# A change to a kernel

A Trainium2 kernel in raw Bass. Each change is traced through the code before it is run; then its result is given, and at the end why.

## The inputs

From the reference program:

~~~python
D_MODEL = 1024
BATCH = 1
SEQ = 256
DEPTH = 1
DEC_BATCH = 8
DEC_SEQ = 1
PAST_LEN = 1024
PAGE_SIZE = 128
ATT_HEADS = 8
ATT_HD = D_MODEL // ATT_HEADS
ATT_W = ATT_HEADS * ATT_HD
ROT_DIM = ATT_HD // 4
ROPE_THETA = 500000.0
MOBA_BLOCK = 256
MOBA_TOPK = 3
Q_BLOCK = 64
ML_HEADS = 4
ML_HD = D_MODEL // ML_HEADS
ML_W = ML_HEADS * ML_HD
ML_CHUNK = 64
EPS = 1e-6
SPLIT_SIZES = (ATT_W, ATT_W, ATT_W, ATT_W, ML_W, ML_W, ML_W, ML_W, ML_W, D_MODEL, D_MODEL, ML_HEADS, ML_HEADS)
PROJ_W = 4 * ATT_W + 5 * ML_W + 2 * D_MODEL + 2 * ML_HEADS
kernel_name = 'moba_mlstm_parallel_hybrid_step'
_drawn_inputs = setup_inputs
def setup_inputs(seed: int = 0) -> dict:
    key = jax.random.key(seed)
    ks = jax.random.split(key, 20)
    n_pages = PAST_LEN // PAGE_SIZE
    n_used = DEC_BATCH * n_pages
    n_pool = (n_used * 5) // 4
    nrm = jax.random.normal
    page_table = jax.random.permutation(ks[0], n_pool)[:n_used].reshape(DEC_BATCH, n_pages).astype(jnp.int32)
    b_gates = jnp.concatenate([0.1 * nrm(ks[1], (DEPTH, ML_HEADS)), 3.0 + 0.5 * nrm(ks[2], (DEPTH, ML_HEADS))], axis=-1)
    return {
        'x_prompt': nrm(ks[3], (BATCH, SEQ, D_MODEL), jnp.float32),
        'x_sample': nrm(ks[4], (DEC_BATCH, DEC_SEQ, D_MODEL), jnp.float32),
        'cache_k': nrm(ks[5], (DEPTH, n_pool, PAGE_SIZE, ATT_HEADS, ATT_HD), jnp.float32),
        'cache_v': nrm(ks[6], (DEPTH, n_pool, PAGE_SIZE, ATT_HEADS, ATT_HD), jnp.float32),
        'page_table': page_table,
        'state_mlstm_C': 0.05 * nrm(ks[7], (DEPTH, DEC_BATCH, ML_HEADS, ML_HD, ML_HD), jnp.float32),
        'state_mlstm_n': 0.1 * nrm(ks[8], (DEPTH, DEC_BATCH, ML_HEADS, ML_HD), jnp.float32),
        'state_mlstm_m': 0.5 * nrm(ks[9], (DEPTH, DEC_BATCH, ML_HEADS), jnp.float32),
        'norm_w': 1.0 + 0.02 * nrm(ks[10], (DEPTH, D_MODEL), jnp.float32),
        'w_in': nrm(ks[11], (DEPTH, D_MODEL, PROJ_W), jnp.float32) * D_MODEL ** -0.5,
        'b_gates': b_gates,
        'q_norm_w': 1.0 + 0.02 * nrm(ks[12], (DEPTH, ATT_HD), jnp.float32),
        'k_norm_w': 1.0 + 0.02 * nrm(ks[13], (DEPTH, ATT_HD), jnp.float32),
        'mh_norm_w': 1.0 + 0.02 * nrm(ks[14], (DEPTH, ML_HD), jnp.float32),
        'w_proj_attn': nrm(ks[15], (DEPTH, ATT_W, D_MODEL), jnp.float32) * ATT_W ** -0.5,
        'w_proj_mlstm': nrm(ks[16], (DEPTH, ML_W, D_MODEL), jnp.float32) * ML_W ** -0.5,
        'w_out': nrm(ks[17], (DEPTH, D_MODEL, D_MODEL), jnp.float32) * D_MODEL ** -0.5,
    }
def setup_inputs(seed=0):
    import zlib
    import numpy as np
    out = dict(_drawn_inputs(seed))
    spreads = {}
    factors = {'cache_k': 3.907,
     'cache_v': 3.163,
     'q_norm_w': 8.0,
     'k_norm_w': 7.568,
     'mh_norm_w': 23.896}
    for name, (base, spread) in spreads.items():
        noise = np.random.default_rng([zlib.crc32(name.encode()), seed]).standard_normal(out[name].shape)
        drawn = base * np.exp(spread * noise) if base else spread * noise
        out[name] = __import__('jax').numpy.asarray(drawn.astype(out[name].dtype))
    for name, factor in factors.items():
        out[name] = (out[name] * factor).astype(out[name].dtype)
    return out
~~~

## The kernel

This version passes the check below. Parts that the changes do not touch are left out, as marked.

~~~python
from contextlib import ExitStack
import numpy as np
import concourse.bass as bass
from concourse import mybir
F32 = mybir.dt.float32
F32R = mybir.dt.float32r
I32 = mybir.dt.int32
ALU = mybir.AluOpType
ACT = mybir.ActivationFunctionType
AX = mybir.AxisListType
ds = bass.ds
P = 128
D = 1024
SEQ = 256
NB = 8
T = SEQ + NB
KC = D // P
HEADS = 8
HD = 128
MH = 4
MHD = 256
EC = MHD // P
# ... lines 23 to 35 left out
GROUPS = [AK, MQ, MK, MV, AV, AZ, MO, MZ]
CHUNKS = 2 * len(GROUPS)
WRAW = 2
WSPLIT = 4
AHEAD = 3
# ... lines 41 to 48 left out
def at(j, per, k, base=0):
    return j * per + (base + k)
class Chain:
# ... lines 52 to 57 left out
    def step(self, ins):
        self.n += 1
        ins.then_inc(self.sem, 1)
def build(nc, a, o):
    ctx = ExitStack()
    with ctx:
# ... lines 64 to 81 left out
        cslot = sb("cslot", [P, CSLOTS, EC, MHD])
# ... lines 83 to 89 left out
        zraw = sb("zraw", [P, 3, 2, T])
        zsig = sb("zsig", [P, 2, 2, T])
        k_nat = sb("k_nat", [P, 2, 256])
        v_nat = sb("v_nat", [P, 2, 256])
        mk_nat = sb("mk_nat", [P, 2, 256])
        mv_nat = sb("mv_nat", [P, 2, 256])
        mks = sb("mks", [NB, MHD])
        mvs = sb("mvs", [NB, MHD])
# ... lines 98 to 101 left out
        nnew = sb("nnew", [1, MHD])
# ... lines 103 to 131 left out
        hs = sb("hs", [NB, MHD])
# ... lines 133 to 136 left out
        wk = [ctx.enter_context(nc.psum_tensor(f"wk{i}", [P, 512], F32)) for i in range(4)]
# ... lines 138 to 155 left out
        ctmp = zsig[:, :, :, :].rearrange("p a c t -> p (a c t)")[:, 0:2 * EC * MHD].rearrange("p (b c e) -> p b c e", b=2, c=EC)
        nso = vT[0:NB, 0, 0:MHD]
        accd = qbc[0:2 * HEADS, 0, :].rearrange("p (h d) -> p h d", h=HEADS)
        gr = zraw[0:MH].rearrange("p a c t -> p (a c) t")
        epi = zraw[:, 0, :, :].rearrange("p c t -> p (c t)")[:, 0:512].rearrange("p (i n) -> p i n", i=8)
# ... lines 161 to 186 left out
        proj, norm_ps, qbc_ps, ktr_ps, mktr_ps, st_ps, bc_ps, mvtr_ps, g_ps, avtr_ps, den_ps, num_ps = (
            sem(n) for n in "proj norm_ps qbc_ps ktr_ps mktr_ps st_ps bc_ps mvtr_ps g_ps avtr_ps den_ps num_ps".split())
        qc_ps, vbc_ps, cn_ps, l_ps, pv_ps, sc_ps, acct_ps, ptr_ps, pvh_ps, hst_ps, mln_ps = (
            sem(n) for n in "qc_ps vbc_ps cn_ps l_ps pv_ps sc_ps acct_ps ptr_ps pvh_ps hst_ps mln_ps".split())
        evac, qbc_ready, rs_ready, w_ready, ctmp_ready, prob_ready, cn_ready, att_exp, sig_ready, pT_ready, sqh_ready, mrs_ready = (
            sem(n) for n in "evac qbc_ready rs_ready w_ready ctmp_ready prob_ready cn_ready att_exp sig_ready pT_ready sqh_ready mrs_ready".split())
        selc_ready, kT_ready, knat_ready, mk_ready, wl_ready, mv_ready, qm_ready, sw_ready, vnat_ready, g_read, mx_ready = (
            sem(n) for n in "selc_ready kT_ready knat_ready mk_ready wl_ready mv_ready qm_ready sw_ready vnat_ready g_read mx_ready".split())
        va_ready, h_ready, pm_ready, c_ready, l_read, accr_ready, smax_ready, acc_ready, p_ready, qc_read, hs_ready, attg_ready, hst_read, hmo_ready, mlg_ready, nso_ready, silu_ready = (
            sem(n) for n in "va_ready h_ready pm_ready c_ready l_read accr_ready smax_ready acc_ready p_ready qc_read hs_ready attg_ready hst_read hmo_ready mlg_ready nso_ready silu_ready".split())
        vhi_ready, vlo_ready, v2_used, plo_ready = sem("vhi_ready"), sem("vlo_ready"), sem("v2_used"), sem("plo_ready")
        table_load, gmax_ready = sem("table_load"), sem("gmax_ready")
        st_k, st_v, st_c, st_n, st_ns, st_misc, st_y = (sem(n) for n in "st_k st_v st_c st_n st_ns st_misc st_y".split())
# ... lines 200 to 206 left out
        def _(sp):
# ... lines 208 to 222 left out
            with sp.Fori(0, JOBS) as j:
                for n, g in enumerate(GROUPS):
                    load_w(4 + n, w_in[:, :, ds(j * 256 + g, 256)], at(j, CHUNKS, 2 * n - 2, HEADS))
            late = [w_in[:, :, GA:GA + D], w_in[:, :, GM:GM + D]]
            late += [a[name][0].rearrange("(k p) n -> p k n", p=P) for name in ("w_proj_attn", "w_proj_mlstm", "w_out")]
            for m, view in enumerate(late):
                for q in range(4):
                    load_w(4 * m + q, view[:, :, q * 256:(q + 1) * 256], at(JOBS, CHUNKS, 2 * (4 * m + q) - 2, HEADS))
# ... lines 231 to 243 left out
            sp.wait_ge(st_k, 16 * (JOBS + 1))
            sp.wait_ge(st_v, 16 * (JOBS + 1))
# ... lines 246 to 252 left out
        def _(pool):
            pool.dma_start(ptab[:, :], a["page_table"].rearrange("(o b) n -> o (b n)", o=1)).then_inc(table_load, 16)
            pool.wait_ge(table_load, 16)
            def page(cache, tile, b, pg, used):
                phys = pool.value_load(ptab[0:1, ds(b * PAGES + pg, 1)], min_val=0, max_val=cache.shape[1] - 1)
                pool.wait_ge(used, at(b, PAGES, pg + 1))
                src = cache[0, ds(phys, 1)].rearrange("o t h d -> t (o h d)")
                return pool.dma_start(tile, src)
            def keys(b, pages):
                for pg in pages:
                    page(a["cache_k"], kpages[:, pg % KSLOTS, :], b, pg, k_used).then_inc(kload[pg % KSLOTS], 16)
            def values(b, pages):
                for pg in pages:
                    page(a["cache_v"], vpages[:, pg % VSLOTS, :], b, pg, vlo_ready).then_inc(vload[pg % VSLOTS], 16)
# ... lines 267 to 274 left out
            def step(j, last):
                b = j * 2
                keys(b, second)
                keys(b + 1, first)
                all_max(j, 0)
                keys(b + 1, second)
                if not last:
                    keys(b + 2, first)
                all_max(j, 1)
                values(b, second)
                values(b + 1, first)
                values(b + 1, second)
                if not last:
                    values(b + 2, first)
            with pool.Fori(0, JOBS - 1) as j:
                step(j, False)
            step(JOBS - 1, True)
        @block.tensor
        def _(pe):
# ... lines 294 to 329 left out
            for h in range(HEADS + 1):
                if h < HEADS:
                    if h == 0:
                        pe.wait_ge(xlo_ready, KC)
                    if h >= 2:
                        pe.wait_ge(evac, h - 1)
                    project(pj[h % 2], h % WSPLIT, xn2, h + 1)
                if h >= 1:
                    g = h - 1
                    pe.wait_ge(evac, g + 1)
# ... lines 340 to 357 left out
            with pe.Fori(0, JOBS) as j:
                def chunk(c):
                    pe.wait_ge(evac, at(j, CHUNKS, c - 1, HEADS))
                    project(pj[c % 2], c % WSPLIT, xn2, at(j, CHUNKS, c + 1, HEADS))
# ... lines 362 to 368 left out
                def block_sums(odd, bank):
                    pe.wait_ge(k_used, at(j, 16, 8 * odd + 8, KSLOTS))
                    mm(bank[:, 0:64], ones_w, sco[:, odd].rearrange("p a h -> p (a h)"), start=True, stop=True).then_inc(g_ps, 1)
                def query_states(bs):
                    for b in bs:
                        pe.wait_ge(cload[b % CSLOTS], at(j, 32, 16 * (b // CSLOTS + 1)))
                        for d in range(EC):
                            last = mm(wk[2][0:NB, 0:MHD], qmask[:, d, b, :], cslot[:, b % CSLOTS, d, :],
                                      start=(b == 0 and d == 0), stop=(b == NB - 1 and d == EC - 1), skip_group_check=True)
                    last.then_inc(qc_ps, 1)
                def value_rows(pair, bank):
                    for i in range(2):
                        last = mm(bank[:, i * MHD:(i + 1) * MHD], ident[0:NB, 2 * pair + i:2 * pair + i + 1].broadcast_to([NB, P]), mvs[:, :], start=True, stop=True)
# ... lines 382 to 385 left out
                def cached_values(odd, pages):
                    pe.wait_ge(accr_ready, at(j, 2, odd + 1))
                    pe.wait_ge(plo_ready, at(j, 2, odd + 1))
                    for pg in pages:
                        for half in range(2):
                            cut = slice(half * 512, (half + 1) * 512)
                            if half == 0:
                                pe.wait_ge(vhi_ready, at(j, 16, 8 * odd + pg + 1))
                            mm(pa[half][0:2 * HEADS, :], prob2[:, odd, pg, :], v2[:, pg % 2, 0, cut], start=(pg == 0), stop=False)
                            if half == 0:
                                pe.wait_ge(vlo_ready, at(j, 16, 8 * odd + pg + 1, VSLOTS))
                            last = mm(pa[half][0:2 * HEADS, :], prob2[:, odd, pg, :], v2[:, pg % 2, 1, cut],
                                      start=False, stop=(pg == PAGES - 1))
                        last.then_inc(v2_used, 1)
# ... lines 400 to 405 left out
                chunk(0)
                chunk(1)
                chunk(2)
                for i in range(2):
                    pe.wait_ge(evac, at(j, CHUNKS, i + 1, HEADS))
                    pe.wait_ge(qbc_ready, at(j, 4, 2 * i + 2))
                    norm_sums(wk[2 * i], wk[2 * i + 1], i, kT[:, i, :])
                chunk(3)
                chunk(4)
# ... lines 415 to 418 left out
                last.then_inc(ktr_ps, 1)
                chunk(5)
                pe.wait_ge(evac, at(j, CHUNKS, 6, HEADS))
# ... lines 422 to 424 left out
                last.then_inc(mktr_ps, 1)
                for i in range(2):
                    last = tr(wk[2][0:NB, i * P:(i + 1) * P], mkT[:, i, SEQ:T], P)
                last.then_inc(mktr_ps, 1)
                chunk(6)
                block_sums(0, wk[3])
                pe.wait_ge(knat_ready, at(j, 1, 1))
                mm(wk[0][:, :], selc[0:MH, 2:3].broadcast_to([MH, P]), rows[:, :, :].rearrange("p a t -> p (a t)"), start=True, stop=True).then_inc(bc_ps, 1)
                chunk(7)
                pe.wait_ge(evac, at(j, CHUNKS, 8, HEADS))
                pe.wait_ge(mk_ready, at(j, 2, 2))
# ... lines 436 to 438 left out
                last.then_inc(mvtr_ps, 1)
                for i in range(2):
                    last = tr(wk[2][0:NB, i * P:(i + 1) * P], rawT[:, i, SEQ:T], P)
                last.then_inc(mvtr_ps, 1)
                chunk(8)
                pe.wait_ge(g_read, at(j, 2, 1))
                for i in range(2):
                    mm(wk[3][:, 0:SEQ], mkT[:, i, 0:P], mqT[:, i, 0:SEQ], start=(i == 0), stop=(i == 1))
                for i in range(2):
                    last = mm(wk[3][:, SEQ:384], mkT[:, i, P:SEQ], mqT[:, i, P:SEQ], start=(i == 0), stop=(i == 1))
                last.then_inc(st_ps, 1)
                chunk(9)
                pe.wait_ge(evac, at(j, CHUNKS, 10, HEADS))
                pe.wait_ge(mv_ready, at(j, 2, 2))
                for t in range(2):
# ... lines 454 to 460 stand in the diff
                mm(wk[3][:, P:SEQ], ones_w, sw[:, SEQ:384], start=False, stop=True).then_inc(den_ps, 1)
                for e in range(EC):
                    mm(wk[0][:, e * SEQ:(e + 1) * SEQ], mv_nat[:, 0, e * P:(e + 1) * P], sw[:, 0:SEQ], start=True, stop=False)
                    last = mm(wk[0][:, e * SEQ + P:(e + 1) * SEQ], mv_nat[:, 1, e * P:(e + 1) * P], sw[:, SEQ:384],
                              start=False, stop=True)
                last.then_inc(num_ps, 1)
# ... lines 467 to 475 stand in the diff
                for d in range(EC):
                    for t in range(2):
                        last = mm(wk[0][:, d * MHD:(d + 1) * MHD], mk_nat[:, t, d * P:(d + 1) * P], va[:, t, :],
                                  start=(t == 0), stop=(t == 1))
                last.then_inc(cn_ps, 1)
                chunk(12)
                pe.wait_ge(ctmp_ready, at(j, 8, 2))
                for t in range(2):
                    col = SEQ - 1 if t == 0 else 383
                    last = mm(wk[1][0:1, 0:MHD], wt[:, col:col + 1], mk_nat[:, t, :], start=(t == 0), stop=(t == 1))
                last.then_inc(cn_ps, 1)
                pe.wait_ge(ctmp_ready, at(j, 8, 4))
                prob_sums(0, wk[3])
                cached_values(0, (0, 1))
                chunk(13)
                pe.wait_ge(cn_ready, at(j, 2, 2))
                prompt_scores(0)
# ... lines 493 to 502 stand in the diff
                        last = mm(wk[2][0:NB, MHD + g:MHD + g + 1], qprod[:, g, d, :], ones[:, 0:1],
                                  start=False, stop=(d == EC - 1), skip_group_check=True)
                last.then_inc(qc_ps, 1)
                cached_values(0, (6, 7))
                for i in range(2):
                    bank = wk[1 + 2 * i]
                    pe.wait_ge(p_ready, at(j, 2, i + 1))
                    tr(bank[:, 0:P], att[:, i, 0:P], P)
                    tr(bank[:, P:SEQ], att[:, i, P:SEQ], P)
                    tr(bank[:, SEQ:384], att[:, i, SEQ:384], P).then_inc(ptr_ps, 1)
                for i in range(2):
                    bank = wk[1 + 2 * i]
                    pe.wait_ge(pT_ready, at(j, 2, i + 1))
                    mm(bank[:, 0:SEQ], v_nat[:, 0, i * P:(i + 1) * P], pT[:, i, 0:SEQ], start=True, stop=False)
                    mm(bank[:, P:SEQ], v_nat[:, 1, i * P:(i + 1) * P], pT[:, i, SEQ:384], start=False, stop=True)\
                        .then_inc(pvh_ps, 1)
# ... lines 519 to 524 stand in the diff
                    last = columns_of(wk[0][:, e * NB:(e + 1) * NB], hs[:, e * P:(e + 1) * P], ident[0:NB, 0:NB])
                last.then_inc(hst_ps, 1)
                pe.wait_ge(attg_ready, at(j, 2, 2))
                prob_sums(1, wk[1])
                cached_values(1, (2, 3))
                pe.wait_ge(sqh_ready, at(j, 1, 1))
                for e in range(EC):
# ... lines 532 to 538 stand in the diff
            banks = pj + pa
            pe.wait_ge(evac, at(JOBS, CHUNKS, 0, HEADS))
            pe.wait_ge(acc_ready, 2 * JOBS + 1)
            pe.wait_ge(mlg_ready, JOBS + 1)
            pe.wait_ge(ep_dve, 1)
            mm(wk[0][:, 0:64], ones_w, epi[:, 0, :], start=True, stop=True)
            tr(wk[1][0:64, 0:P], kTs[:, :, :].rearrange("p h b -> p (h b)"), P)
            tr(wk[1][0:64, P:2 * P], vTs[:, :, :].rearrange("p h b -> p (h b)"), P).then_inc(ep_ps, 1)
            def y_rows(c):
                pe.wait_ge(yT_ready, c + 1)
                if c >= 4:
# ... lines 550 to 553 left out
            for i in range(5 * KC):
# ... lines 555 to 564 left out
                project(banks[i % 4], i % WSPLIT, (xn2, xn2, att2, mlg2, mrg2)[m], at(JOBS, CHUNKS, i + 1, HEADS))
# ... lines 566 to 569 left out
        def _(act):
# ... lines 571 to 575 left out
            for s in (st_k, st_v, st_c, st_n, st_ns):
# ... lines 577 to 585 left out
            def split_hi(j, c):
                pair = c // 2
                act.wait_ge(wload[pair % WRAW], at(j, 64, 16 * (pair // WRAW + 3)))
                act.wait_ge(proj, at(j, CHUNKS, c + 1 - WSPLIT, HEADS))
                A(w2[:, c % WSPLIT, 0], wraw[:, pair % WRAW, :, (c % 2) * P:(c % 2 + 1) * P], ACT.Copy).then_inc(whi_ready, 1)
            def first_hi(h):
# ... lines 592 to 594 left out
                A(w2[:, h % WSPLIT, 0], wraw[:, (h // 2) % WRAW, :, (h % 2) * P:(h % 2 + 1) * P], ACT.Copy).then_inc(whi_ready, 1)
            for k in range(KC):
                if k % 2 == 0:
                    act.wait_ge(xt_ps, k + 1)
                    A(xnT[:, k, :], wk[k % 4][:, 0:T], ACT.Copy, scale=normw[:, k:k + 1]).then_inc(xt_even, 1)
# ... lines 600 to 602 left out
                A(xn2[:, 0, k, :], xnT[:, k, :], ACT.Copy).then_inc(xhi_ready, 1)
# ... lines 604 to 608 left out
            def head_copy(c, dst, w, i):
                act.wait_ge(proj, c)
                A(dst, pj[i][:, 0:T], ACT.Copy, scale=w)
                A(sq[:, i, :], pj[i][:, 0:T], ACT.Square).then_inc(evac, 1)
# ... lines 613 to 615 left out
            for h in range(HEADS + 1):
                if h < HEADS:
                    if h + AHEAD < HEADS:
                        first_hi(h + AHEAD)
                    else:
                        split_hi(0, h + AHEAD - HEADS)
# ... lines 622 to 641 left out
            with act.Fori(0, JOBS) as j:
                ch.base, ch.n = at(j, ACT_STEPS, pro), 0
                def copy_chunk(c, dst, scale=1.0):
                    split_hi(j, c + AHEAD)
                    act.wait_ge(proj, at(j, CHUNKS, c + 1, HEADS))
                    A(dst, pj[c % 2][:, 0:T], ACT.Copy, scale=scale).then_inc(evac, 1)
                def outer_rows(b, bank):
                    if b >= 2:
                        act.wait_ge(c_ready, at(j, NB, b - 1))
                    for d in range(EC):
                        last = A(ctmp[:, b % 2, d, :], bank[:, (b % 2) * MHD:(b % 2 + 1) * MHD], ACT.Copy, scale=kc[:, d, b:b + 1])
                    last.then_inc(ctmp_ready, 1)
                def cache_probs(odd):
# ... lines 655 to 657 left out
                    A(prob2[:, odd, :, 0:HEADS], prob[:, odd], ACT.Copy).then_inc(prob_ready, 1)
                def value_hi(odd, pages):
                    for pg in pages:
                        act.wait_ge(vload[pg % VSLOTS], at(j, 64, 16 * (2 * odd + pg // VSLOTS + 1)))
                        act.wait_ge(v2_used, at(j, 16, 8 * odd + pg + 1))
                        A(v2[:, pg % 2, 0, :], vpages[:, pg % VSLOTS, :], ACT.Copy).then_inc(vhi_ready, 1)
# ... lines 664 to 667 left out
                def store_state(b):
                    act.wait_ge(c_ready, at(j, NB, b + 1))
# ... lines 670 to 672 left out
                for i in range(4):
                    act.wait_ge(qbc_ps, at(j, 4, i + 1))
                    A(qbc[:, i // 2, (i % 2) * 512:(i % 2 + 1) * 512], wk[i][:, :], ACT.Copy).then_inc(qbc_ready, 1)
                for i in range(2):
                    split_hi(j, i + AHEAD)
                    head_copy(at(j, CHUNKS, i + 1, HEADS), kT[:, i, :], qkw[:, 1:2], i)
                copy_chunk(2, mqT[:, 0, :])
                for i in range(2):
                    act.wait_ge(norm_ps, at(j, 2, i + 1, HEADS))
                    inv_rms(wk[2 * i][:, 0:T], rs[:, i, :], HD, ch).then_inc(rs_ready, 1)
                copy_chunk(3, mqT[:, 1, :])
                for b in range(CSLOTS):
# ... lines 685 to 694 stand in the diff
                A(wt[:, P:SEQ], wk[0][:, P:SEQ], ACT.Exp, bias=u[0])
                A(emt[:, :], wk[0][:, SEQ:2 * SEQ], ACT.Exp)
                A(wt[:, 0:P], wt[:, 0:P], ACT.Exp, bias=u[0])
                A(wt[:, SEQ:384], wt[:, SEQ:384], ACT.Exp, bias=u[1]).then_inc(w_ready, 1)
# ... lines 699 to 704 stand in the diff
                outer_rows(0, wk[1])
                outer_rows(1, wk[1])
                copy_chunk(11, zraw[:, 0, 1, :])
                act.wait_ge(vbc_ps, at(j, 4, 2))
                outer_rows(2, wk[3])
                outer_rows(3, wk[3])
                value_hi(0, (0, 1))
                act.wait_ge(cn_ps, at(j, 2, 1))
                A(cnew[:, :, :].rearrange("p c e -> p (c e)"), wk[0][:, :], ACT.Copy).then_inc(cn_ready, 1)
                copy_chunk(12, zraw[:, 2, 0, :])
                act.wait_ge(cn_ps, at(j, 2, 2))
                act.wait_ge(st_n, at(j, 16, 16))
                A(nnew[:, :], wk[1][0:1, 0:MHD], ACT.Copy).then_inc(cn_ready, 1)
                value_hi(0, (2, 3))
                for b in range(CSLOTS):
                    store_state(b)
                act.wait_ge(cn_ready, at(j, 2, 2))
                act.dma_start(o["C_p"][0, 0, ds(j, 1), :, :].rearrange("o (c p) e -> p (o c) e", p=P),
                              cnew[:, :, :]).then_inc(st_c, 16)
                act.dma_start(o["n_p"][0, 0, ds(j, 1), :], nnew[:, :]).then_inc(st_n, 16)
                copy_chunk(13, zraw[:, 2, 1, :])
                cache_probs(1)
                for i in range(2):
                    act.wait_ge(smax_ready, at(j, 2, i + 1))
                    A(att[:, i, 0:P], att[:, i, 0:P], ACT.Exp, scale=SCALE, bias=nm[:, i, 0:1], accum_out=rsum[:, i, 0:1])
# ... lines 730 to 743 stand in the diff
                    act.wait_ge(ptr_ps, at(j, 2, i + 1))
                    A(pT[:, i, :], wk[1 + 2 * i][:, 0:384], ACT.Copy).then_inc(pT_ready, 1)
                value_hi(1, (0, 1))
                act.wait_ge(silu_ready, at(j, 1, 1))
# ... lines 748 to 753 stand in the diff
                value_hi(1, (2, 3))
                act.wait_ge(hmo_ready, at(j, 1, 1))
                A(sq[:, :, :], hT[:, :, :], ACT.Square).then_inc(sqh_ready, 1)
                act.wait_ge(vnat_ready, at(j, 1, 1))
                act.dma_start(o["v_p"][:, ds(j * 256, 256)].rearrange("(t p) c -> p t c", p=P), v_nat[:, :, :]).then_inc(st_v, 16)
                for b in range(CSLOTS, NB):
                    store_state(b)
# ... lines 761 to 766 stand in the diff
                assert ch.n == ACT_STEPS, ("ACT_STEPS", ch.n)
            banks = pj + pa
            act.wait_ge(k_used, at(JOBS, 16, KSLOTS))
            act.wait_ge(vlo_ready, at(JOBS, 16, VSLOTS))
            def rows_of_samples():
                act.wait_ge(ep_ps, 1)
                A(k_nat[0:64, 0, :], wk[1][0:64, 0:2 * P], ACT.Copy).then_inc(ep_act, 1)
                act.wait_ge(ep_act, 2)
                act.dma_start(o["k_s"], k_nat[0:64, 0, 0:P]).then_inc(st_misc, 16)
                act.dma_start(o["v_s"], k_nat[0:64, 0, P:2 * P]).then_inc(st_misc, 16)
            for i in range(5 * KC):
                m, c = i // KC, i % KC
                if i + AHEAD < 5 * KC:
                    split_hi(JOBS, i + AHEAD)
# ... lines 781 to 784 left out
                if i == KC:
                    act.wait_ge(ep_dve, 4)
                    A(att2[:, 0], qT[:, :, :], ACT.Copy).then_inc(a2_hi, 1)
                if i == 2 * KC:
                    act.wait_ge(proj, at(JOBS, CHUNKS, 2 * KC, HEADS))
                    A(mlg2[:, 0], mlg[:, :, :], ACT.Copy).then_inc(a2_hi, 1)
                if m < 2:
                    act.wait_ge(proj, at(JOBS, CHUNKS, i + 1, HEADS))
                    A((sga, sgm)[m][:, c, :], banks[i % 4][:, 0:T], ACT.Sigmoid).then_inc(sg_ready, 1)
                elif m == 3:
                    act.wait_ge(ywk, KC + c + 1)
                    A(mrg2[:, 0, c, :], sgm[:, c, :], ACT.Copy).then_inc(mrg_hi, 1)
                elif m == 4:
                    act.wait_ge(proj, at(JOBS, CHUNKS, i + 1, HEADS))
                    if c >= 2:
                        act.wait_ge(y_ps, c - 1)
                    A(yT[:, c % 2, :], banks[i % 4][:, 0:T], ACT.Copy).then_inc(yT_ready, 1)
        @block.vector
        def _(dve):
# ... lines 804 to 814 left out
            def split_lo(j, c):
                dve.wait_ge(whi_ready, at(j, CHUNKS, c + 1, HEADS))
                lo(c % WSPLIT, (c // 2) % WRAW, c % 2)
# ... lines 818 to 836 left out
            def rope_norm(x, r, ro, done):
                ch.step(V.tensor_tensor(hT[:, 0, :], ro[:, 0:T], sin, ALU.mult))
# ... lines 839 to 841 left out
            for h in range(HEADS):
                if h + AHEAD < HEADS:
                    first_lo(h + AHEAD)
                else:
                    split_lo(0, h + AHEAD - HEADS)
# ... lines 847 to 850 left out
                if h == 1:
# ... lines 852 to 858 left out
                    ch.step(V.tensor_scalar(rows[:, 0, :], gr[:, 5, 0:SEQ], -1.0, None, ALU.mult))
                    V.tensor_scalar(rows[:, 1, :], gr[:, 4, 0:SEQ], -1.0, None, ALU.mult).then_inc(rows_ready, 1)
            ch.step(V.tensor_copy(qTs[:, :, :], qT[:, :, SEQ:T]))
            dve.wait_ge(gtr_ps, 1)
            ch.step(V.tensor_copy(uT[:, :, :], wk[0][:, 0:2 * MH]))
# ... lines 864 to 866 left out
            ch.step(V.tensor_tensor(gN[:, 3, :], gN[:, 2, :], msnew[:, :], ALU.subtract))
            ch.step(V.tensor_tensor(gN[:, 4, :], gN[:, 0, :], msnew[:, :], ALU.subtract))
# ... lines 869 to 880 left out
            with dve.Fori(0, JOBS) as j:
                ch.base, ch.n = at(j, DVE_STEPS, pro), 0
                def page(s):
                    odd, pg = s // PAGES, s % PAGES
                    if pg == 0:
                        dve.wait_ge(qbc_ready, at(j, 4, 2 * odd + 2))
                    dve.wait_ge(kload[pg % KSLOTS], at(j, 64, 16 * (2 * odd + pg // KSLOTS + 1)))
                    for h in range(HEADS):
                        k = kpages[:, pg % KSLOTS, h * HD:(h + 1) * HD]
                        last = V.tensor_tensor_reduce(k, k, qbc[:, odd, h * HD:(h + 1) * HD], 1.0, 0.0, ALU.mult, ALU.add,
                                                      sco[:, odd, pg, h:h + 1])
                    last.then_inc(k_used, 1)
                def select(odd, bank):
                    g4, rk, cmp, cap = (gsm[:, odd, i, :].rearrange("p (n h) -> p n h", n=NBLK) for i in range(4))
                    dve.wait_ge(g_ps, at(j, 2, odd + 1))
                    V.tensor_reduce(g4, bank[:, 0:64].rearrange("p (n q h) -> p n h q", n=NBLK, q=PPB), AX.X, ALU.add).then_inc(g_read, 1)
                    dve.wait_ge(g_read, at(j, 2, odd + 1))
                    prev = rank0
                    for k in range(1, NBLK):
                        n = NBLK - k
                        ch.link(V.tensor_tensor(cmp[:, 0:n], g4[:, 0:n], g4[:, k:NBLK], ALU.is_ge))
                        if k == 1:
                            ch.step(V.tensor_copy(rk[:, 0:1], prev[:, 0:1]))
                            ch.link(V.tensor_tensor(rk[:, k:NBLK], prev[:, k:NBLK], cmp[:, 0:n], ALU.add))
                        else:
                            ch.link(V.tensor_tensor(rk[:, k:NBLK], rk[:, k:NBLK], cmp[:, 0:n], ALU.add))
                        ch.link(V.tensor_tensor(rk[:, 0:n], rk[:, 0:n], cmp[:, 0:n], ALU.subtract))
                    ch.link(V.tensor_scalar(cmp, rk, float(TOPK), 2 * BIG, ALU.is_lt, ALU.mult))
                    ch.link(V.tensor_scalar(cap, cmp, -BIG, None, ALU.add))
                    s4 = sco[:, odd].rearrange("p (n q) h -> p n q h", q=PPB)
                    ch.link(V.tensor_tensor(s4, s4, cap.unsqueeze(2).broadcast_to([P, NBLK, PPB, HEADS]), ALU.min))
                    V.tensor_reduce(mx[:, odd, :], sco[:, odd].rearrange("p a h -> p h a"), AX.X, ALU.max).then_inc(mx_ready, 1)
                def shifted(odd):
                    dve.wait_ge(gmax_ready, at(j, 2, odd + 1))
                    ch.step(V.tensor_copy(gmax[:, ds(j * 2 + odd, 1), :].rearrange("p o h -> p (o h)"), gm[:, odd, :]))
                    V.tensor_tensor(prob[:, odd], sco[:, odd],
                                    gm[:, odd, :].unsqueeze(1).broadcast_to([P, PAGES, HEADS]), ALU.subtract).then_inc(pm_ready, 1)
                def prob_lo(odd):
                    dve.wait_ge(prob_ready, at(j, 4, 2 * odd + 2))
                    V.tensor_tensor(prob2[:, odd, :, HEADS:2 * HEADS], prob[:, odd], prob2[:, odd, :, 0:HEADS], ALU.subtract)\
                        .then_inc(plo_ready, 1)
# ... lines 922 to 930 left out
                def diagonal(odd):
                    dve.wait_ge(v2_used, at(j, 16, 8 * odd + 8, 2))
                    for half in range(2):
                        n = HEADS // 2
                        ch.step(V.tensor_tensor(accd[:, half * n:(half + 1) * n, :],
# ... lines 936 to 943 left out
                def new_state(b):
                    dve.wait_ge(ctmp_ready, at(j, 8, b + 1))
                    dve.wait_ge(qc_ps, at(j, 3, b // CSLOTS + 1))
                    V.scalar_tensor_tensor(out=cslot[:, b % CSLOTS], in0=cslot[:, b % CSLOTS],
                                           scalar=bcg[:, 0, ds(j, 1), b:b + 1].rearrange("p o c -> p (o c)"),
                                           in1=ctmp[:, b % 2], op0=ALU.mult, op1=ALU.add).then_inc(c_ready, 1)
                dve.wait_ge(mrs_ready, at(j, 1, 1))
                dve.wait_ge(acc_ready, at(j, 2, 1))
                ch.step(V.tensor_copy(selc[:, 2:3], ident[0:NB, ds(j, 1)]))
                V.tensor_copy(selc[:, 0:2], ident[0:NB, ds(j * 2, 2)]).then_inc(selc_ready, 1)
                ch.step(V.tensor_copy(qTc[:, :, :], qT[:, ds(j * 2, 2), :]))
                ch.step(V.tensor_copy(w3[:, :], wN[:, :, ds(j, 1)].rearrange("p g o -> p (g o)")))
                page(0)
                page(1)
                split_lo(j, 0 + AHEAD)
                page(2)
                page(3)
                split_lo(j, 1 + AHEAD)
                page(4)
                for i in range(2):
                    dve.wait_ge(norm_ps, at(j, 2, i + 1, HEADS))
                    dve.wait_ge(rs_ready, at(j, 2, i + 1, HEADS))
                    rope_norm(kT[:, i, :], rs[:, i, :], wk[2 * i + 1], kT_ready)
# ... lines 967 to 1025 stand in the diff
                                               op0=ALU.mult, op1=ALU.max))
                ch.link(V.reciprocal(dn[:, :], dn[:, :]))
# ... lines 1028 to 1038 stand in the diff
                shifted(1)
                value_lo(0, (2, 3))
                split_lo(j, 13 + AHEAD)
                for i in range(2):
                    dve.wait_ge(sc_ps, at(j, 2, i + 1))
                    ch.link(V.tensor_tensor(att[:, i, :], wk[1 + 2 * i][:, 0:384], mask3, ALU.add))
                    ch.step(V.tensor_reduce(nm[:, i, 0:1], att[:, i, 0:P], AX.X, ALU.max))
                    ch.link(V.tensor_reduce(nm[:, i, 1:2], att[:, i, P:384], AX.X, ALU.max))
                    V.tensor_scalar(nm[:, i, :], nm[:, i, :], -SCALE, None, ALU.mult).then_inc(smax_ready, 1)
                value_lo(0, (4, 5))
                split_lo(j, 14 + AHEAD)
                prob_lo(1)
                for i in range(2):
                    dve.wait_ge(att_exp, at(j, 2, i + 1))
                    ch.link(V.reciprocal(rsum[:, i, :], rsum[:, i, :]))
# ... lines 1054 to 1062 stand in the diff
                dve.wait_ge(qc_ps, at(j, 3, 3))
                ch.link(V.tensor_scalar(sm1[:, 0:1], wk[2][0:NB, MHD + 1:MHD + 2], w3[:, 1:2], None, ALU.mult))
                ch.link(V.scalar_tensor_tensor(out=sm1[:, 1:2], in0=wk[2][0:NB, MHD:MHD + 1], scalar=w3[:, 0:1], in1=sm1[:, 0:1],
                                               op0=ALU.mult, op1=ALU.add))
                ch.link(V.tensor_tensor(sm1[:, 2:3], sm1[:, 1:2], w3[:, 2:3], ALU.max))
                ch.link(V.scalar_tensor_tensor(out=sm1[:, 2:3], in0=sm1[:, 1:2], scalar=-1.0, in1=sm1[:, 2:3],
                                               op0=ALU.mult, op1=ALU.max))
# ... lines 1070 to 1077 stand in the diff
                diagonal(0)
                for i in range(2):
                    dve.wait_ge(pvh_ps, at(j, 2, i + 1))
                    V.tensor_tensor(qT[:, ds(j * 2 + i, 1), 0:SEQ].rearrange("p o t -> p (o t)"), wk[1 + 2 * i][:, 0:SEQ],
                                    zraw[:, 0, i, 0:SEQ], ALU.mult).then_inc(attg_ready, 1)
                value_lo(1, (0, 1))
# ... lines 1084 to 1090 stand in the diff
                    new_state(b)
                prob_sums(1, wk[1])
# ... lines 1093 to 1098 stand in the diff
                                                   op0=ALU.mult, op1=ALU.mult))
                dve.wait_ge(dve_step, ch.base + ch.n)
                V.tensor_tensor(mlg[:, ds(j * 2, 2), :], hT[:, :, :], zraw[:, 1], ALU.mult).then_inc(mlg_ready, 1)
                value_lo(1, (6, 7))
                diagonal(1)
                sample_out(1)
                assert ch.n == DVE_STEPS, ("DVE_STEPS", ch.n)
            ch.base, ch.n = JOBS * DVE_STEPS + pro, 0
            dve.wait_ge(dve_step, ch.base)
            E = [epi[:, i, :].rearrange("p (h b) -> p h b", h=HEADS) for i in range(8)]
            hb = "p b h -> p h b"
            def token_scores():
# ... lines 1111 to 1115 left out
                ch.step(V.tensor_tensor(E[4], gmax[:, :, :].rearrange(hb), E[2], ALU.subtract))
                ch.link(V.tensor_tensor(E[5], E[1], E[2], ALU.subtract))
                dve.sem_inc(ep_dve, 2)
            def merged_samples():
# ... lines 1120 to 1123 left out
                ch.step(V.tensor_tensor(E[7], accS[:, :, :].rearrange(hb), E[4], ALU.mult))
# ... lines 1125 to 1131 left out
            for i in range(5 * KC + 1):
                m, c = i // KC, i % KC
                if i + AHEAD < 5 * KC:
                    split_lo(JOBS, i + AHEAD)
# ... lines 1136 to 1143 left out
                if m == 2:
                    dve.wait_ge(proj, at(JOBS, CHUNKS, i + 1, HEADS))
                    dve.wait_ge(sg_ready, c + 1)
                    V.tensor_tensor(sga[:, c, :], banks[i % 4][:, 0:T], sga[:, c, :], ALU.mult).then_inc(ywk, 1)
                elif m == 3:
                    dve.wait_ge(proj, at(JOBS, CHUNKS, i + 1, HEADS))
# ... lines 1150 to 1154 left out
                elif i > 4 * KC:
# ... lines 1156 to 1159 left out
                    for t in range(3):
                        M = P if t < 2 else NB
                        cut = slice(c * P, (c + 1) * P)
                        last = V.tensor_tensor(yout[0:M, t, cut], wk[c % 4][0:M, t * P:(t + 1) * P], xres[t][0:M, cut], ALU.add)
# ... lines 1164 to 1191 left out
_OUTS = [("y_p", (1, SEQ, D)), ("y_s", (NB, 1, D)), ("k_p", (SEQ, D)), ("v_p", (SEQ, D)),
         ("C_p", (1, 1, MH, MHD, MHD)), ("n_p", (1, 1, MH, MHD)), ("m_p", (MH, 1)),
         ("k_s", (HEADS * NB, HD)), ("v_s", (HEADS * NB, HD)),
         ("C_s", (1, NB, MH, MHD, MHD)), ("n_s", (1, NB, MH, MHD)), ("m_s", (1, NB, MH))]
# ... lines 1196 to 1226 left out
~~~

## The check

Each version is built for the chip and then run in the instruction-level simulator with its race detector on. The run must end, and the outputs must be finite and agree with the reference within bounds. A version can fail by a data race, a semaphore race, a deadlock, NaN or inf, wrong values, a read of memory that it has not written, or a refusal by the build. The simulator fills memory that was never written with NaN and refuses most reads of bytes that still belong to an earlier tile. The race detector takes semaphore waits and drains, with what follows from them, as order. Queue order serves between TensorE's matmuls and transposes, except in the row-tile case below; on another engine it does not order a compute instruction's write after an earlier compute instruction's read, whatever the distance. It also counts as data races, when nothing orders them, two engines on one PSUM bank and 32-partition quadrant, reads included; two matmuls from different row tiles of one tiling mode into one bank and quadrant; and two Pool instructions in which different Q7 cores both read or both write the same 16 partitions, the cores being counted from each operand's start partition. A wait on an engine's compute instruction covers its earlier compute instructions. Most reads of SBUF or PSUM bytes last written under another tensor's name are refused, padding included.

## Change 1, to the kernel above

~~~diff
--- before.py
+++ after.py
@@ -454,7 +454,6 @@
                     for i in range(2):
                         last = tr(wk[2][:, t * 256 + i * P:t * 256 + (i + 1) * P], vT[:, i, t * P:(t + 1) * P], P)
                 last.then_inc(avtr_ps, 1)
-                block_sums(1, wk[1])
                 chunk(10)
                 pe.wait_ge(sw_ready, at(j, 1, 1))
                 mm(wk[3][:, 0:SEQ], ones_w, sw[:, 0:SEQ], start=True, stop=False)
@@ -467,9 +466,10 @@
                 pe.wait_ge(qm_ready, at(j, 1, 1))
                 pe.wait_ge(vnat_ready, at(j, 1, 1))
                 query_states(range(CSLOTS))
+                block_sums(1, wk[1])
+                chunk(11)
                 pe.wait_ge(g_read, at(j, 2, 2))
                 value_rows(0, wk[1])
-                chunk(11)
                 pe.wait_ge(h_ready, at(j, 1, 1))
                 value_rows(1, wk[3])
                 pe.wait_ge(va_ready, at(j, 1, 1))
@@ -493,10 +493,8 @@
                 pe.wait_ge(l_read, at(j, 2, 1))
                 prompt_scores(1)
                 cached_values(0, (2, 3))
-                chunk(14)
                 cached_values(0, (4, 5))
                 value_rows(2, wk[0])
-                chunk(15)
                 query_states(range(CSLOTS, NB))
                 for g in range(2):
                     for d in range(EC):
@@ -519,6 +517,7 @@
                 pe.wait_ge(qc_read, at(j, 1, 1))
                 value_rows(3, wk[2])
                 cached_values(1, (0, 1))
+                chunk(14)
                 pe.wait_ge(ctmp_ready, at(j, 8, 6))
                 pe.wait_ge(hs_ready, at(j, 1, 1))
                 for e in range(EC):
@@ -532,7 +531,9 @@
                     last = mm(wk[3][:, 0:T], ones_w, sq[:, e, :], start=(e == 0), stop=(e == 1))
                 last.then_inc(mln_ps, 1)
                 sample_columns()
-                cached_values(1, (4, 5, 6, 7))
+                cached_values(1, (4, 5))
+                chunk(15)
+                cached_values(1, (6, 7))
                 pe.wait_ge(accr_ready, at(j, 2, 3))
                 pe.wait_ge(acc_ready, at(j, 2, 2))
                 sample_columns()
@@ -685,10 +686,21 @@
                     load_state(b)
                 copy_chunk(4, mkT[:, 0, :], MHD ** -0.5)
                 copy_chunk(5, mkT[:, 1, :], MHD ** -0.5)
+                act.wait_ge(ktr_ps, at(j, 1, 1))
+                act.wait_ge(st_k, at(j, 16, 16))
+                A(k_nat[:, :, :].rearrange("p t c -> p (t c)"), wk[0][:, :], ACT.Copy).then_inc(knat_ready, 1)
+                act.wait_ge(mktr_ps, at(j, 2, 1))
+                A(mk_nat[:, :, :].rearrange("p t c -> p (t c)"), wk[1][:, :], ACT.Copy).then_inc(mk_ready, 1)
+                act.wait_ge(mktr_ps, at(j, 2, 2))
+                A(mks[:, :], wk[2][0:NB, 0:MHD], ACT.Copy).then_inc(mk_ready, 1)
                 copy_chunk(6, rawT[:, 0, :])
                 copy_chunk(7, rawT[:, 1, :])
                 act.wait_ge(st_ns, at(j, 16, 16))
                 copy_chunk(8, vT[:, 0, :])
+                act.wait_ge(mvtr_ps, at(j, 2, 1))
+                A(mv_nat[:, :, :].rearrange("p t c -> p (t c)"), wk[1][:, :], ACT.Copy).then_inc(mv_ready, 1)
+                act.wait_ge(mvtr_ps, at(j, 2, 2))
+                A(mvs[:, :], wk[2][0:NB, 0:MHD], ACT.Copy).then_inc(mv_ready, 1)
                 act.wait_ge(bc_ps, at(j, 1, 1))
                 act.wait_ge(wl_ready, at(j, 1, 1))
                 u = [uT[:, t, ds(j, 1)] for t in range(2)]
@@ -699,6 +711,9 @@
                 copy_chunk(9, vT[:, 1, :])
                 act.wait_ge(knat_ready, at(j, 1, 1))
                 act.dma_start(o["k_p"][:, ds(j * 256, 256)].rearrange("(t p) c -> p t c", p=P), k_nat[:, :, :]).then_inc(st_k, 16)
+                act.wait_ge(avtr_ps, at(j, 1, 1))
+                act.wait_ge(st_v, at(j, 16, 16))
+                A(v_nat[:, :, :].rearrange("p t c -> p (t c)"), wk[2][:, :], ACT.Copy).then_inc(vnat_ready, 1)
                 copy_chunk(10, zraw[:, 0, 0, :])
                 cache_probs(0)
                 act.wait_ge(vbc_ps, at(j, 4, 1))
@@ -730,14 +745,11 @@
                     A(att[:, i, P:384], att[:, i, P:384], ACT.Exp, scale=SCALE, bias=nm[:, i, 1:2],
                       accum_out=rsum[:, i, 1:2]).then_inc(att_exp, 1)
                 value_hi(0, (4, 5))
-                copy_chunk(14, zraw[:, 1, 0, :])
                 for b in range(CSLOTS, NB):
                     load_state(b)
-                copy_chunk(15, zraw[:, 1, 1, :])
-                act.wait_ge(evac, at(j, CHUNKS, 16, HEADS))
+                act.wait_ge(evac, at(j, CHUNKS, 14, HEADS))
                 act.wait_ge(c_ready, at(j, NB, CSLOTS))
-                A(zsig[:, :, :, :].rearrange("p a c t -> p (a c t)"), zraw[:, 0:2].rearrange("p a c t -> p (a c t)"),
-                  ACT.Sigmoid).then_inc(sig_ready, 1)
+                A(zsig[:, 0], zraw[:, 0], ACT.Sigmoid).then_inc(sig_ready, 1)
                 value_hi(0, (6, 7))
                 A(zraw[:, 2], zraw[:, 2], ACT.Sigmoid).then_inc(sig_ready, 1)
                 for i in range(2):
@@ -748,6 +760,7 @@
                 act.wait_ge(vbc_ps, at(j, 4, 3))
                 outer_rows(4, wk[0])
                 outer_rows(5, wk[0])
+                copy_chunk(14, zraw[:, 1, 0, :])
                 act.wait_ge(vbc_ps, at(j, 4, 4))
                 outer_rows(6, wk[2])
                 outer_rows(7, wk[2])
@@ -761,6 +774,10 @@
                 act.wait_ge(nso_ready, at(j, 1, 1))
                 act.dma_start(o["n_s"][0, :, ds(j, 1), :].rearrange("b o d -> b (o d)"), nso).then_inc(st_ns, 16)
                 value_hi(1, (4, 5))
+                copy_chunk(15, zraw[:, 1, 1, :])
+                act.wait_ge(evac, at(j, CHUNKS, 16, HEADS))
+                act.wait_ge(c_ready, at(j, NB, NB))
+                A(zsig[:, 1], zraw[:, 1], ACT.Sigmoid).then_inc(sig_ready, 1)
                 act.wait_ge(mln_ps, at(j, 1, 1))
                 inv_rms(wk[3][:, 0:T], rs[:, 0, :], MHD, ch).then_inc(mrs_ready, 1)
                 value_hi(1, (6, 7))
@@ -967,59 +984,41 @@
                     dve.wait_ge(kT_ready, at(j, 2, i + 1))
                 ch.step(V.tensor_copy(kTs[:, ds(j * 2, 2), :], kT[:, :, SEQ:T]))
                 split_lo(j, 2 + AHEAD)
-                dve.wait_ge(ktr_ps, at(j, 1, 1))
-                dve.wait_ge(st_k, at(j, 16, 16))
-                V.tensor_copy(k_nat[:, :, :], wk[0][:, :]).then_inc(knat_ready, 1)
-                split_lo(j, 3 + AHEAD)
                 page(5)
                 page(6)
+                split_lo(j, 3 + AHEAD)
+                page(7)
                 split_lo(j, 4 + AHEAD)
-                dve.wait_ge(mktr_ps, at(j, 2, 1))
-                V.tensor_copy(mk_nat[:, :, :], wk[1][:, :]).then_inc(mk_ready, 1)
-                dve.wait_ge(mktr_ps, at(j, 2, 2))
-                V.tensor_copy(mks[:, :], wk[2][0:NB, 0:MHD]).then_inc(mk_ready, 1)
-                page(7)
                 split_lo(j, 5 + AHEAD)
+                select(0, wk[3])
                 page(8)
-                select(0, wk[3])
                 dve.wait_ge(bc_ps, at(j, 1, 1))
                 ch.step(V.tensor_tensor(wt[:, 0:P], wk[0][:, 0:P], triT, ALU.add))
                 V.tensor_tensor(wt[:, SEQ:384], wk[0][:, P:SEQ], triT, ALU.add).then_inc(wl_ready, 1)
                 page(9)
                 split_lo(j, 6 + AHEAD)
-                dve.wait_ge(mvtr_ps, at(j, 2, 1))
-                V.tensor_copy(mv_nat[:, :, :], wk[1][:, :]).then_inc(mv_ready, 1)
-                dve.wait_ge(mvtr_ps, at(j, 2, 2))
-                V.tensor_copy(mvs[:, :], wk[2][0:NB, 0:MHD]).then_inc(mv_ready, 1)
                 page(10)
-                page(11)
-                split_lo(j, 7 + AHEAD)
                 dve.wait_ge(st_ps, at(j, 1, 1))
                 dve.wait_ge(w_ready, at(j, 1, 1))
                 V.tensor_tensor(sw[:, :], wk[3][:, 0:384], wt[:, :], ALU.mult).then_inc(sw_ready, 1)
-                split_lo(j, 8 + AHEAD)
-                page(12)
+                split_lo(j, 7 + AHEAD)
+                page(11)
                 for d in range(EC):
                     ch.step(V.tensor_tensor(qmask[:, d], mqT[:, d, SEQ:T].unsqueeze(1).broadcast_to([P, NB, NB]), delta, ALU.mult))
                 ch.step(V.tensor_tensor(qprod[:, 0], nT[:, ds(j, 1), :, :].rearrange("p o c b -> p (o c) b"), mqT[:, :, SEQ:T], ALU.mult))
                 ch.step(V.tensor_tensor(kc[:, :, :], mkT[:, :, SEQ:T], bcg[:, 1, ds(j, 1), :].broadcast_to([P, EC, NB]), ALU.mult))
                 V.tensor_tensor(qprod[:, 1], mkT[:, :, SEQ:T], mqT[:, :, SEQ:T], ALU.mult).then_inc(qm_ready, 1)
-                dve.wait_ge(avtr_ps, at(j, 1, 1))
-                dve.wait_ge(st_v, at(j, 16, 16))
+                split_lo(j, 8 + AHEAD)
+                dve.wait_ge(evac, at(j, CHUNKS, 10, HEADS))
                 ch.step(V.tensor_copy(vTs[:, ds(j * 2, 2), :], vT[:, :, SEQ:T]))
-                V.tensor_copy(v_nat[:, :, :], wk[2][:, :]).then_inc(vnat_ready, 1)
-                page(13)
-                split_lo(j, 9 + AHEAD)
-                page(14)
-                page(15)
-                shifted(0)
-                split_lo(j, 10 + AHEAD)
+                dve.wait_ge(mv_ready, at(j, 2, 1))
                 for t in range(2):
                     col = SEQ - 1 if t == 0 else 383
                     if t == 0:
                         dve.wait_ge(st_c, at(j, 16, 16))
                     last = V.tensor_scalar(va[:, t, :], mv_nat[:, t, :], wt[:, col:col + 1], None, ALU.mult)
                 last.then_inc(va_ready, 1)
+                page(12)
                 dve.wait_ge(den_ps, at(j, 1, 1))
                 ch.link(V.tensor_tensor(dn[:, :], wk[3][:, 0:SEQ], emt[:, :], ALU.max))
                 ch.link(V.scalar_tensor_tensor(out=dn[:, :], in0=wk[3][:, 0:SEQ], scalar=-1.0, in1=dn[:, :],
@@ -1028,11 +1027,17 @@
                 dve.wait_ge(num_ps, at(j, 1, 1))
                 V.tensor_tensor(hT[:, :, 0:SEQ], wk[0][:, :].rearrange("p (e t) -> p e t", e=EC),
                                 dn[:, :].unsqueeze(1).broadcast_to([P, EC, SEQ]), ALU.mult).then_inc(h_ready, 1)
+                split_lo(j, 9 + AHEAD)
+                page(13)
+                shifted(0)
+                split_lo(j, 10 + AHEAD)
+                page(14)
+                page(15)
+                prob_lo(0)
                 select(1, wk[1])
-                prob_lo(0)
-                split_lo(j, 11 + AHEAD)
                 for b in range(CSLOTS):
                     new_state(b)
+                split_lo(j, 11 + AHEAD)
                 value_lo(0, (0, 1))
                 split_lo(j, 12 + AHEAD)
                 prob_sums(0, wk[3])
@@ -1054,9 +1059,8 @@
                     ch.step(V.tensor_scalar(att[:, i, 0:P], att[:, i, 0:P], rsum[:, i, 0:1], None, ALU.mult))
                     V.tensor_scalar(att[:, i, P:384], att[:, i, P:384], rsum[:, i, 1:2], None, ALU.mult).then_inc(p_ready, 1)
                 split_lo(j, 15 + AHEAD)
-                dve.wait_ge(sig_ready, at(j, 2, 1))
-                ch.step(V.tensor_tensor(zraw[:, 0], zraw[:, 0], zsig[:, 0], ALU.mult))
-                V.tensor_tensor(zraw[:, 1], zraw[:, 1], zsig[:, 1], ALU.mult).then_inc(silu_ready, 1)
+                dve.wait_ge(sig_ready, at(j, 3, 1))
+                V.tensor_tensor(zraw[:, 0], zraw[:, 0], zsig[:, 0], ALU.mult).then_inc(silu_ready, 1)
                 dve.wait_ge(silu_ready, at(j, 1, 1))
                 ch.step(V.tensor_copy(qT[:, ds(j * 2, 2), SEQ:T], zraw[:, 0, :, SEQ:T]))
                 value_lo(0, (6, 7))
@@ -1070,8 +1074,10 @@
                 ch.link(V.reciprocal(sm1[:, 3:4], sm1[:, 2:3]))
                 V.tensor_scalar(hs[:, :], wk[2][0:NB, 0:MHD], w3[:, 0:1], None, ALU.mult).then_inc(qc_read, 1)
                 dve.wait_ge(qc_read, at(j, 1, 1))
+                dve.wait_ge(mv_ready, at(j, 2, 2))
                 ch.link(V.scalar_tensor_tensor(out=hs[:, :], in0=mvs[:, :], scalar=sm1[:, 0:1], in1=hs[:, :], op0=ALU.mult, op1=ALU.add))
                 V.tensor_scalar(hs[:, :], hs[:, :], sm1[:, 3:4], None, ALU.mult).then_inc(hs_ready, 1)
+                dve.wait_ge(mk_ready, at(j, 2, 2))
                 ch.link(V.tensor_scalar(nso, mks[:, :], w3[:, 1:2], None, ALU.mult))
                 V.scalar_tensor_tensor(out=nso, in0=nnat[:, ds(j * MHD, MHD)], scalar=w3[:, 0:1], in1=nso,
                                        op0=ALU.mult, op1=ALU.add).then_inc(nso_ready, 1)
@@ -1084,7 +1090,7 @@
                 for b in range(CSLOTS, CSLOTS + 2):
                     new_state(b)
                 dve.wait_ge(hst_ps, at(j, 1, 1))
-                dve.wait_ge(sig_ready, at(j, 2, 2))
+                dve.wait_ge(sig_ready, at(j, 3, 2))
                 ch.link(V.tensor_copy(hT[:, :, SEQ:T], wk[0][:, 0:EC * NB].rearrange("p (e b) -> p e b", e=EC)))
                 V.tensor_tensor(hT[:, :, :], hT[:, :, :], zraw[:, 2], ALU.mult).then_inc(hmo_ready, 1)
                 for b in range(CSLOTS + 2, NB):
@@ -1093,6 +1099,8 @@
                 value_lo(1, (2, 3))
                 value_lo(1, (4, 5))
                 sample_out(0)
+                dve.wait_ge(sig_ready, at(j, 3, 3))
+                ch.step(V.tensor_tensor(zraw[:, 1], zraw[:, 1], zsig[:, 1], ALU.mult))
                 dve.wait_ge(mrs_ready, at(j, 1, 2))
                 for e in range(EC):
                     ch.step(V.scalar_tensor_tensor(out=hT[:, e, :], in0=hT[:, e, :], scalar=mhw[:, e:e + 1], in1=rs[:, 0, :],
~~~

### Trace

1. The hunks, in order.
- PE: `block_sums(1, wk[1])` leaves the place before chunk(10). It now stands after `query_states(range(CSLOTS))`, and chunk(11) moves ahead of `value_rows(0, wk[1])`.
- PE: chunk(14) and chunk(15) leave the middle of the job. chunk(14) goes after `cached_values(1, (0, 1))`, and chunk(15) goes between pages (4,5) and (6,7) of odd 1.
- ACT: takes over the PSUM copies to k_nat, mk_nat, mks, mv_nat, mvs and v_nat (wk[0], wk[1], wk[2]).
- ACT: `copy_chunk(14)` moves below `outer_rows(5, wk[0])`, and `copy_chunk(15)` below `value_hi(1, (4, 5))`. The sigmoid is split in two, so sig_ready counts 3 per job.
- DVE: loses those copies. Pages, selects and split_lo calls are reordered, and vTs waits on evac.
- DVE: the silu is split. The `zraw[:, 1]` part moves after sample_out(0), and new mv_ready and mk_ready waits appear.

2. The moved copies. Is wk[0] free when ACT reads it for k_nat? ACT waits `ktr_ps`, and the next PE writer of wk[0], the `bc_ps` matmul, waits `knat_ready`. mk_nat and mks (wk[1], wk[2]) are guarded by `mk_ready` 2 before the mvtr transposes. mv_nat and mvs are guarded by `mv_ready` 2 before the avtr transposes, and v_nat (wk[2]) by `vnat_ready` before `query_states`. ScalarE may read PSUM and write SBUF. Each semaphore still has one incrementing engine. The banks close.

3. Reuse of those SBUF tiles in the next job. mks and mvs are read on DVE before `nso_ready` is incremented, and ACT waits `nso_ready` before the n_s DMA, so its later writes follow. k_nat and v_nat keep their st_k and st_v waits. The removed DVE wait on avtr_ps also guarded nso, which lies in vT. That write now follows DVE's wait on `qc_ps` 3, which PE raises long after its avtr transposes. Closed.

4. vTs now waits `evac` at(j,16,10,8) = 16j+18, which is copies 0 to 9, so vT chunks 8 and 9 are both written. va waits `mv_ready` 1, and w_ready was already waited for above the sw multiply. Closed.

5. `block_sums(1, wk[1])` waits for page(15), at(j,16,16,KSLOTS). Can DVE reach page(15) while PE stands there?
- Ahead of it come den_ps and num_ps, both raised earlier on PE.
- split_lo(12) needs split_hi(12), issued in copy_chunk(9).
- split_lo(13) needs split_hi(13), issued in copy_chunk(10), and that needs only chunk(10), already done.
- shifted(0) needs Pool's maximum after select(0), and select(0) now stands before page(8).
- prob_lo(0) needs cache_probs(0), which ACT issues before its vbc_ps wait.
So page(15) and then select(1) are reached. The wk[1] bank was freed by mv_ready. This place closes.

6. The middle of the job. new_state(0..3) needs ctmp_ready 1 to 4. ACT's outer_rows(2) waits c_ready, and copy_chunk(11) needs chunk(11), which now comes before value_rows(0). split_lo(14) needs split_hi(14), in copy_chunk(11). split_lo(15) needs split_hi(15), in copy_chunk(12). split_lo(16), which is `13 + AHEAD`, needs split_hi(16), in copy_chunk(13). All of these are still issued early, so progress reaches prompt_scores.

7. The next split. The diff moves `copy_chunk(14)` on ACT; does the matching DVE call move? The line `split_lo(j, 14 + AHEAD)` is in no hunk. It stays after `value_lo(0, (4, 5))` and before `prob_lo(1)`. Its body is `dve.wait_ge(whi_ready, at(j, CHUNKS, c + 1, HEADS))` with c = 17. For j = 0 the target is 18 + 8 = 26.

8. Count of whi_ready. The prologue gives 8 from first_hi, plus split_hi of chunks 0, 1 and 2 (h = 5, 6, 7), so 11. In job 0, head_copy chunks 0 and 1 issue split_hi 3 and 4. copy_chunk(2) to copy_chunk(13) issue 5 to 16, which is 14 increments in all, total 25. Number 26 is split_hi(17), issued only by `split_hi(j, c + AHEAD)` at the head of `copy_chunk(14)`.

9. What ACT must pass before the moved copy_chunk(14). After copy_chunk(13) come cache_probs(1), the two smax_ready waits and exps, value_hi(0,(4,5)), load_state, the sigmoids and value_hi(0,(6,7)). Then come `act.wait_ge(ptr_ps, at(j, 2, i + 1))`, value_hi(1,(0,1)), `act.wait_ge(silu_ready, at(j, 1, 1))`, vbc_ps 3, and outer_rows 4 and 5.

10. Does ptr_ps arrive? PE raises it after `pe.wait_ge(p_ready, at(j, 2, i + 1))`. DVE raises p_ready in the softmax scaling of att, which follows `split_lo(j, 14 + AHEAD)` in its queue. DVE is stopped at that split on whi_ready 26. So DVE waits for ACT's split_hi(17), ACT waits for PE's ptr_ps, and PE waits for DVE's p_ready. ACT may be stopped even earlier: value_hi(0,(6,7)) waits v2_used for pages 4 and 5, which PE gives after plain waits. Either way it cannot reach copy_chunk(14).

11. Could another line break the cycle? silu_ready is a second arc of the same kind, because the DVE silu also follows the stuck split. ScalarE and VectorE queues are strict FIFO, as the Trainium skill's PSUM page states, so neither engine can run ahead past its wait. The ACT body between copy_chunk(13) and copy_chunk(14) is printed, and no other split_hi stands there. The undisplayed helpers serve other purposes by their calls. `split_lo(j, 15 + AHEAD)` has the same problem with copy_chunk(15).

12. The later places, such as the `zsig[:, 1]` half against ctmp and the late chunk(15), lie beyond this stop in job 0 and are not reached. The earlier moves in steps 2 to 6 closed on their semaphores. The forecast is a certain circular wait in the first job, on every schedule: DVE at whi_ready 26 against 25, ACT at ptr_ps, PE at p_ready.

Verdict before the run: it deadlocks (chance of passing: 3 in 100).

### Result

The version deadlocked.

~~~text
DeadlockException: Deadlock detected!
simulate(): machine quiescent with 47 timeline(s) still parked — deadlock:
  core 0 I-2239: parked on SemWait { wait: SyncWait { sync_type: semaphore, id: 212, ant_name: Some("vlo_ready"), wait_mode: sem_ge_reg, wait_value: None, wait_reg: Some("PE_tmp_1704") }, receive_overhead_ns: 29 }
  core 0 I-2260: parked on 
~~~

## Trying a fix

Steps 7 to 11 found it: `split_lo(j, 14 + AHEAD)` holds DVE. The cut message's I-2239 on `vlo_ready` fits PE in `cached_values(0, (6, 7))`, just before step 10's `p_ready`: its `value_lo` follows that split. Both late splits must follow their `split_hi`.

~~~diff
--- before.py
+++ after.py
@@ -1052,5 +1052,4 @@
                     V.tensor_scalar(nm[:, i, :], nm[:, i, :], -SCALE, None, ALU.mult).then_inc(smax_ready, 1)
                 value_lo(0, (4, 5))
-                split_lo(j, 14 + AHEAD)
                 prob_lo(1)
                 for i in range(2):
@@ -1059,5 +1058,4 @@
                     ch.step(V.tensor_scalar(att[:, i, 0:P], att[:, i, 0:P], rsum[:, i, 0:1], None, ALU.mult))
                     V.tensor_scalar(att[:, i, P:384], att[:, i, P:384], rsum[:, i, 1:2], None, ALU.mult).then_inc(p_ready, 1)
-                split_lo(j, 15 + AHEAD)
                 dve.wait_ge(sig_ready, at(j, 3, 1))
                 V.tensor_tensor(zraw[:, 0], zraw[:, 0], zsig[:, 0], ALU.mult).then_inc(silu_ready, 1)
@@ -1090,4 +1088,5 @@
                 for b in range(CSLOTS, CSLOTS + 2):
                     new_state(b)
+                split_lo(j, 14 + AHEAD)
                 dve.wait_ge(hst_ps, at(j, 1, 1))
                 dve.wait_ge(sig_ready, at(j, 3, 2))
@@ -1099,4 +1098,5 @@
                 value_lo(1, (2, 3))
                 value_lo(1, (4, 5))
+                split_lo(j, 15 + AHEAD)
                 sample_out(0)
                 dve.wait_ge(sig_ready, at(j, 3, 3))
~~~

After `new_state(5)`, ACT needs nothing more from DVE to issue `split_hi(17)`. After `value_lo(1, (4, 5))`, it needs nothing more to issue `split_hi(18)`. Each split still runs once, in order, before the next job's `split_lo(j, 0 + AHEAD)`, so counts and step totals hold. The printed `zsig` and `ctmp` reuse is covered by `c_ready` and `silu_ready`. A race or wait in a left-out helper, hidden by the first stall, remains the main risk. Chance of passing: 86 in 100.

The patched version passed the check.

The pass bears out the cycle and the new places together; neither `split_lo` move was tested alone, and the patched version was not run on a chip. The patch cures the fault and keeps every hunk's aim, giving up only the early low halves of chunks 17 and 18. Hoisting `split_hi(17)` on ACT should serve for the first (not run), but `split_hi(18)` waits for the late chunk(14). The try names only `c_ready` and `silu_ready` for the reuse of `zsig` and `ctmp`. These cover it within a job. Between DVE's read of `zsig[:, 1]` and the next job's `outer_rows(1, wk[1])` the order comes from ACT's waits on DVE, such as `wl_ready`. Reading the message as page 6 was an inference, since no page is named.

## Why change 1 failed

A queue that waits for an increment must not hold, behind that wait, work which the increment's own engine needs first. Before the change `copy_chunk(14)` and `copy_chunk(15)` stood ahead of ACT's `ptr_ps` and `silu_ready` waits, so both high halves came in time. By the Trainium skill's PSUM page the ScalarE and VectorE queues are strict FIFO, so a chip would hang too (not run).

The trace in hindsight. The trace's verdict was right. Steps 7 and 8 decided it: 26 wanted, 25 given.

Step 10 asks whether `ptr_ps` arrives and has PE waiting for `p_ready`; step 12 repeats "PE at p_ready". By the code PE stops earlier, in `cached_values(0, (6, 7))`, on `vlo_ready`, whose `value_lo(0, (6, 7))` also stands behind the stuck split. The cycle is the same with a different third arc.

Step 5 says of split_hi(13) "that needs only chunk(10)"; it waits for `wload` and for `proj` at 10 past the base, so chunks 0 to 9.

Step 8's first three prologue increments and step 11's "undisplayed helpers" rest on left-out lines. Step 11 also named the second fault, `split_lo(j, 15 + AHEAD)`, which the patched version moves too.

To carry over. When an instruction that raises a semaphore, or a helper that holds one, moves later in an engine's queue, find every wait on another engine that counts it. List what stands behind that wait in its in-order queue, and check that the first engine needs none of it, directly or through a third engine, before it reaches the increment.
